# A change to a kernel

A Trainium2 kernel in Tile. Each change is traced through the code before it is run; then its result is given, and at the end why.

## The inputs

From the reference program:

~~~python
D_MODEL = 1024
BATCH = 1
SEQ = 1024
DEPTH = 2
CHUNK = 64
N_META = 16
EPS = 1e-6
GLA_HEADS = 4
GLA_DV = D_MODEL // 2 // GLA_HEADS
GLA_DK = GLA_DV // 2
GLA_LOWRANK = 16
GLA_TAU = 16.0
FOX_DH = 64
FOX_HEADS = D_MODEL // 2 // FOX_DH
Q_BLOCK = 128
FORGET_BIAS_INIT = 4.0
D_FF = 128 * (-(-8 * D_MODEL // (3 * 128)))
CONV_W = 3
GLA_WIDTH = GLA_HEADS * GLA_DV
FOX_WIDTH = FOX_HEADS * FOX_DH
MIX_WIDTH = GLA_WIDTH + FOX_WIDTH
IN_SIZES = (GLA_HEADS * GLA_DK, GLA_HEADS * GLA_DK, GLA_WIDTH, GLA_WIDTH, GLA_LOWRANK,
            FOX_WIDTH, FOX_WIDTH, FOX_WIDTH, FOX_HEADS)
N_IN = sum(IN_SIZES)
kernel_name = "hymba_style_gla_fox_convffn_streaming"
_drawn_inputs = setup_inputs
def setup_inputs(seed: int = 0) -> dict:
    key = jax.random.key(seed)
    ks = jax.random.split(key, 16)
    def nrm(k, shape, scale):
        return jax.random.normal(k, shape, jnp.float32) * scale
    return {
        'x': nrm(ks[0], (BATCH, SEQ, D_MODEL), 1.0),
        'meta_tokens': nrm(ks[1], (N_META, D_MODEL), 1.0),
        'attn_norm': 1.0 + nrm(ks[2], (DEPTH, D_MODEL), 0.02),
        'w_in': nrm(ks[3], (DEPTH, D_MODEL, N_IN), D_MODEL ** -0.5),
        'w_alpha_up': nrm(ks[4], (DEPTH, GLA_LOWRANK, GLA_HEADS * GLA_DK), GLA_LOWRANK ** -0.5),
        'b_alpha': nrm(ks[5], (DEPTH, GLA_HEADS * GLA_DK), 0.1),
        'b_forget': FORGET_BIAS_INIT + nrm(ks[6], (DEPTH, FOX_HEADS), 0.5),
        'gla_norm': 1.0 + nrm(ks[7], (DEPTH, GLA_WIDTH), 0.02),
        'fox_norm': 1.0 + nrm(ks[8], (DEPTH, FOX_WIDTH), 0.02),
        'w_out': nrm(ks[9], (DEPTH, MIX_WIDTH, D_MODEL), MIX_WIDTH ** -0.5),
        'ffn_norm': 1.0 + nrm(ks[10], (DEPTH, D_MODEL), 0.02),
        'w_up': nrm(ks[11], (DEPTH, D_MODEL, 2 * D_FF), D_MODEL ** -0.5),
        'conv_w': nrm(ks[12], (DEPTH, CONV_W, 2 * D_FF), CONV_W ** -0.5),
        'conv_b': nrm(ks[13], (DEPTH, 2 * D_FF), 0.02),
        'w_down': nrm(ks[14], (DEPTH, D_FF, D_MODEL), D_FF ** -0.5),
        'final_norm': 1.0 + nrm(ks[15], (D_MODEL,), 0.02),
    }
def setup_inputs(seed=0):
    import zlib
    import numpy as np
    out = dict(_drawn_inputs(seed))
    spreads = {}
    factors = {'gla_norm': 5.837,
     'fox_norm': 3.224,
     'ffn_norm': 3.241,
     'conv_b': 3.03,
     'final_norm': 2.872}
    for name, (base, spread) in spreads.items():
        noise = np.random.default_rng([zlib.crc32(name.encode()), seed]).standard_normal(out[name].shape)
        drawn = base * np.exp(spread * noise) if base else spread * noise
        out[name] = __import__('jax').numpy.asarray(drawn.astype(out[name].dtype))
    for name, factor in factors.items():
        out[name] = (out[name] * factor).astype(out[name].dtype)
    return out
~~~

## The kernel

This version passes the check below. Parts that the changes do not touch are left out, as marked.

~~~python
from contextlib import ExitStack
import numpy as np
import concourse.bass as bass
import concourse.tile as tile
from concourse import mybir
from concourse._compat import with_exitstack
from concourse.masks import make_identity
F32 = mybir.dt.float32
F32R = mybir.dt.float32r
BF16 = mybir.dt.bfloat16
AF = mybir.ActivationFunctionType
ALU = mybir.AluOpType
AX = mybir.AxisListType
PSUM = bass.MemoryType.PSUM
DRAM = bass.MemoryType.DRAM
D = 1024
SEQ = 1024
DEPTH = 2
META = 16
T = META + SEQ
KD = D // 128
NFF = 22
EPS = 1e-6
BIG = 3.0e38
CH = [(0, 400), (400, 384), (784, 256)]
CH_LAST = [(14, 386), (400, 384), (784, 256)]
# ... lines 27 to 32 stand in the diff
V_AN, V_FN, V_BA, V_CW, V_CB, V_GN, V_XN, V_BF = 0, 8, 16, 18, 150, 194, 198, 202
NV = 203
V_FIN = DEPTH * NV
FGROUPS = [(0, 4), (4, 4), (8, 4), (12, 4), (16, 3), (19, 3)]
NSPLIT = 4
# ... lines 38 to 43 stand in the diff
        return ids
    def drop(self, ids):
# ... lines 46 to 52 stand in the diff
        return Slot(t, id)
    def put(self, *slots):
        for s in slots:
            self.free.append(s.id)
class Slot:
    def __init__(self, t, id):
        self.t, self.id = t, id
    def __getitem__(self, i):
        return self.t[i]
class PsumTags:
    def __init__(self, tags):
        self.tags = tags
    def tile(self, shape, dtype, tag, name):
        pool, bufs = self.tags[tag]
        return pool.tile(shape, dtype, tag=tag, name=name, bufs=bufs)
class Work:
    def __init__(self):
        self.q, self.left, self.boxes, self.debt = [], 0.0, [], 0.0
    def after(self, box):
        i = self.boxes.index(box) + 1
        return self.boxes[i] if i < len(self.boxes) else None
    def add(self, gen, cost):
        self.q.append(gen)
        self.left += cost
    def run(self, us):
        us += self.debt
        while us > 0 and self.q:
            try:
                c = next(self.q[0])
# ... lines 82 to 91 left out
class Kern:
    def __init__(self, ctx, tc, hT0, wm, wd, vec, wau, out):
        self.tc, self.nc, self.ctx = tc, tc.nc, ctx
        self.hT0, self.wm, self.wd, self.wau_d, self.out = hT0, wm, wd, wau, out
        nc = self.nc
        nc.scalar.preload_act_table_set("natural_log_exp_and_others")
        c = ctx.enter_context(tc.tile_pool(name="consts", bufs=1))
        self.vec = c.tile([128, V_FIN + 8], F32, name="vec")
        nc.scalar.dma_start(self.vec[:], vec)
        self.ident = c.tile([128, 128], F32, name="ident")
        make_identity(nc, self.ident[:])
# ... lines 103 to 108 left out
        self.wp = ctx.enter_context(tc.tile_pool(name="w", bufs=3))
        self.slots = Slots()
        self.slots.add(ctx.enter_context(tc.tile_pool(name="slots", bufs=1)), NSLOT, "s")
        dp = ctx.enter_context(tc.tile_pool(name="dr", bufs=1, space=DRAM))
        self.hd = [dp.tile([128, T], F32, name=f"hd{k}") for k in range(KD)]
        self.mixd = [dp.tile([128, T], F32, name=f"mixd{k}") for k in range(KD)]
        self.ogd = [dp.tile([128, T], F32, name=f"ogd{k}") for k in range(4)]
        self.cd = dp.tile([8, T], F32, name="cd")
        self.later = []
        self.att = False
    def v(self, lyr, off, i=0, rows=slice(None)):
        o = lyr * NV + off + i
        return self.vec[rows, o:o + 1]
    def weights(self, src, slots=None):
        nc = self.nc
        nk = src.shape[1]
        parts = []
        if slots:
            HI, LO = slots
        for k0 in range(0, nk, 4):
            n = min(4, nk - k0)
            raw = self.wp.tile([128, 4, 128], F32, tag="raw", name="raw", bufs=4)
            nc.sync.dma_start(raw[:, :n, :], src[:, k0:k0 + n, :])
            if slots:
                hi, lo = HI[:, k0:k0 + 4, :], LO[:, k0:k0 + 4, :]
            else:
                hi = self.wp.tile([128, 4, 128], F32R, tag="hi", name="hi")
                lo = self.wp.tile([128, 4, 128], F32R, tag="lo", name="lo")
            nc.scalar.copy(hi[:, :n, :], raw[:, :n, :])
            eng = nc.gpsimd if self.att else nc.vector
            eng.tensor_tensor(out=lo[:, :n, :], in0=raw[:, :n, :], in1=hi[:, :n, :].bitcast(F32), op=ALU.subtract)
            for k in range(n):
                parts.append((hi[:, k, :], lo[:, k, :]))
        return parts
    def narrow_weights(self, src):
        nc = self.nc
        parts = []
        for k0 in range(0, src.shape[1], 4):
            raw = self.wp.tile([128, 4, 128], F32, tag="raw", name="raw", bufs=4)
            nc.sync.dma_start(raw[:], src[:, k0:k0 + 4, :])
            both = self.wp.tile([128, 4, 128], F32R, tag="hi", name="both")
            nc.scalar.copy(both[:, :, 0:64], raw[:, :, 0:64])
            nc.vector.tensor_tensor(out=both[:, :, 64:128], in0=raw[:, :, 0:64],
                                    in1=both[:, :, 0:64].bitcast(F32), op=ALU.subtract)
            parts += [both[:, k, :] for k in range(4)]
        return parts
    def stream(self, tiles):
        ahead = None
        for i, (src, f) in enumerate(tiles):
            w = ahead if ahead is not None else self.weights(src)
# ... lines 159 to 167 left out
        todo, self.later = self.later, []
        for f in todo:
            f()
    def unit(self, pp, box, src, ks, xs, c0, n, evac, before=None):
# ... lines 172 to 189 left out
    def add_tile(self, work, pp, src, xs, chunks, evac, ks=range(KD), w=None, before=None):
        box = {"src": src, "work": work}
        if w is not None:
            box["w"] = w
        work.boxes.append(box)
        for j, (c0, n) in enumerate(chunks):
            work.add(self.unit(pp, box, src, ks, xs, c0, n, evac, (before or {}).get(j)), len(ks) * 3 * mm_us(n))
# ... lines 197 to 203 left out
        for (c0, n), ps in zip(chunks, pss):
# ... lines 205 to 220 left out
    def norm_feed(self, nm, k, h, c0, n, add=None):
# ... lines 222 to 230 left out
    def norm_square(self, nm, h, c0, n, add=None):
        nc = self.nc
        first = c0 not in nm["fed"]
# ... lines 234 to 237 left out
        else:
            sq = nm["tp"].tile([128, 400], F32, tag="sq", name="sq", bufs=2)
            nc.scalar.activation(sq[:, :n], h, AF.Square)
            (add or nc.gpsimd).tensor_tensor(out=acc, in0=acc, in1=sq[:, :n], op=ALU.add)
    def norm_scale(self, nm, pp, c0, n, tag="mm"):
        nc = self.nc
        r = nm["r"][:, c0:c0 + n]
        if c0 not in nm["done"]:
            nm["done"].add(c0)
            ps = pp.tile([128, 512], F32, tag=tag, name="ssq")
            nc.tensor.matmul(ps[:, :n], self.ones[:], r, start=True, stop=True)
            tp = nm["tp"]
            vv = tp.tile([128, 400], F32, tag="vv", name="vv", bufs=1)
            y0 = tp.tile([128, 400], F32, tag="y0", name="y0", bufs=1)
            a = tp.tile([128, 400], F32, tag="ra", name="ra", bufs=1)
            nc.vector.tensor_scalar(out=vv[:, :n], in0=ps[:, :n], scalar1=1.0 / D, scalar2=EPS,
                                    op0=ALU.mult, op1=ALU.add)
            self.rsqrt(r, vv[:, :n], y0[:, :n], a[:, :n], nm.pop("pin", False))
        return r
    def split(self, hi, lo, src, scale=None):
        nc = self.nc
        if scale is None:
            nc.scalar.copy(hi, src)
            nc.vector.tensor_tensor(out=lo, in0=src, in1=hi.bitcast(F32), op=ALU.subtract)
        else:
            nc.scalar.mul(hi, src, scale)
            nc.vector.scalar_tensor_tensor(out=lo, in0=src, scalar=scale, in1=hi.bitcast(F32),
                                           op0=ALU.mult, op1=ALU.subtract)
# ... lines 266 to 272 left out
    def head(self, tiles, pp, nm, feed):
        s = self.slots
        held, w, waiting = [], [], []
# ... lines 276 to 280 left out
        for j, (c0, n) in enumerate(CH):
            for t, (src, evac) in enumerate(tiles):
# ... lines 283 to 312 left out
                waiting.append((evac, ps, c0, n))
# ... lines 314 to 320 left out
    def gla_products(self, lyr, p, gp, pp, nm, g):
        nc = self.nc
        s = self.slots
        rs = lambda c0, n: self.norm_scale(nm, pp, c0, n)
# ... lines 325 to 335 left out
        def ev_v(hh):
            def ev(ps, c0, n):
                vt = gp.tile([128, 400], F32, tag="vt", name="vt", bufs=3)
# ... lines 339 to 343 left out
    def gv_store(self, gv, gvm, hh):
        nc = self.nc
        def st(t0, nt, src, meta):
# ... lines 347 to 350 left out
        return st
    def to_natural(self, pp, src, c0, n, store):
        nc = self.nc
        t0, t1 = CTILES[[c for c, _ in CH].index(c0)]
        tr = pp.tile([128, 4, 128], F32, tag="tr", name="tr")
        off, meta = 0, t0 == 0
        if meta:
            nc.tensor.transpose(tr[0:META, 3, :], src[:, 0:META], self.ident[:])
            off, t0 = META, 1
        for j in range(t1 - t0):
            nc.tensor.transpose(tr[:, j, :], src[:, off + 128 * j:off + 128 * j + 128], self.ident[:])
        store(t0, t1 - t0, tr[:, :t1 - t0, :], False)
        if meta:
            store(0, 1, tr[0:META, 3, :], True)
    def gla_decay(self, lyr, p, gp, pp, g):
        nc = self.nc
        rem, gk = g["rem"], g["gk"]
        A = gp.tile([128, T], F32, tag="A", name="A")
        B = gp.tile([128, T], F32, tag="B", name="B")
        for c0, n in CH:
            z = pp.tile([128, 512], F32, tag="S", name="z")
# ... lines 372 to 375 left out
        nc.vector.tensor_tensor_scan(out=A[:], data0=self.reset[:], data1=B[:], initial=0.0,
                                     op0=ALU.mult, op1=ALU.add)
        Ar = A[:, META:T].rearrange("p (c t) -> p c t", t=64)
        Br = B[:, META:T].rearrange("p (c t) -> p c t", t=64)
        nc.vector.tensor_tensor(out=Br, in0=Ar[:, :, 63:64].to_broadcast([128, 16, 64]), in1=Ar,
                                op=ALU.subtract)
        nc.vector.tensor_tensor(out=B[:, 0:META], in0=A[:, META - 1:META].to_broadcast([128, META]),
                                in1=A[:, 0:META], op=ALU.subtract)
# ... lines 384 to 386 left out
        nc.vector.tensor_tensor(out=gk[:, :T], in0=gk[:, :T], in1=B[:], op=ALU.mult)
    def gla_steps(self, lyr, p, gp, pp, g, fill):
        nc = self.nc
        gk, gq, gv, gvm, dec = g["gk"], g["gq"], g["gv"], g["gvm"], g["dec"]
        S = None
        tail = []
        for (c0, n), (t0, t1) in zip([(0, META), (META, 384)] + CH[1:], [(0, 1), (1, 4)] + CTILES[1:]):
            nt = t1 - t0
            rows = META if t0 == 0 else 128
            kd = gp.tile([128, 3, 128], F32, tag="kd", name="kd", bufs=2)
            tr = pp.tile([128, 4, 128], F32, tag="tr", name="tr")
            for j in range(nt):
                nc.tensor.transpose(tr[:rows, j, :], gk[:, c0 + 128 * j:c0 + 128 * j + rows], self.ident[:])
            nc.vector.tensor_copy(kd[:rows, :nt, :], tr[:rows, :nt, :])
            fill(0.5)
            chunks = [(0, 0, META, None)] if t0 == 0 else \
                [(j, 64 * b, 64 * b + 64, 2 * (t0 - 1 + j) + b) for j in range(nt) for b in range(2)]
            o = [pp.tile([128, 4, 128], F32, tag=("av", "tr")[hh], name="o") for hh in range(2)]
            us = []
            ub = {}
            for j, r0, r1, c in chunks:
                if r0 not in ub:
                    ub[r0] = pp.tile([128, 4, 128], F32, tag="S", name="u")
                u = ub[r0][:, j, :]
                us.append(u)
                for hh in range(2):
                    val = gvm[:, hh, :] if t0 == 0 else gv[hh][r0:r1, t0 - 1 + j, :]
# ... lines 414 to 416 left out
            for u, (j, r0, r1, c) in zip(us, chunks):
# ... lines 418 to 420 left out
                else:
                    nc.vector.scalar_tensor_tensor(out=Sn[:], in0=S[:], scalar=dec[:, c:c + 1],
                                                   in1=u, op0=ALU.mult, op1=ALU.add)
                S = Sn
                q0 = c0 + 128 * j + r0
                for hh in range(2):
                    nc.tensor.matmul(o[hh][r0:r1, j, :], gq[64 * hh:64 * hh + 64, q0:q0 + r1 - r0],
                                     S[64 * hh:64 * hh + 64, :], start=True, stop=True)
                fill(0.3)
            ons = []
            for hh in range(2):
                ps = o[hh][:rows, :nt, :]
                sq = gp.tile([128, 3, 128], F32, tag="osq", name="osq")
                nc.scalar.activation(sq[:rows, :nt, :], ps, AF.Square)
                vv = gp.tile([128, 3], F32, tag="ovv", name="ovv", bufs=2)
                nc.vector.tensor_reduce(out=vv[:rows, :nt], in_=sq[:rows, :nt, :], axis=AX.X, op=ALU.add)
                nc.vector.tensor_scalar(out=vv[:rows, :nt], in0=vv[:rows, :nt], scalar1=1.0 / 128,
                                        scalar2=EPS, op0=ALU.mult, op1=ALU.add)
                y0 = gp.tile([128, 3], F32, tag="oy", name="oy", bufs=2)[:rows, :nt]
                a = gp.tile([128, 3], F32, tag="oa", name="oa", bufs=2)[:rows, :nt]
                self.rsqrt(y0, vv[:rows, :nt], y0, a)
                on = gp.tile([128, 3, 128], F32, tag="on", name="on", bufs=2)
                nc.vector.tensor_tensor(out=on[:rows, :nt, :], in0=ps,
                                        in1=y0.unsqueeze(2).to_broadcast([rows, nt, 128]), op=ALU.mult)
                ons.append(on)
            fill(3.0)
            for hh in range(2):
                tr = pp.tile([128, 4, 128], F32, tag="tr", name="tr")
                for j in range(nt):
                    nc.tensor.transpose(tr[:, j, :rows], ons[hh][:rows, j, :], self.ident[:rows, :rows])
                og = gp.tile([128, 384], F32, tag="og", name="og", bufs=2)
                nc.scalar.mul(og[:, :n], tr[:].rearrange("p a b -> p (a b)")[:, :n],
                              self.v(lyr, V_GN, 2 * p + hh))
                nc.gpsimd.dma_start(self.ogd[2 * p + hh][:, c0:c0 + n], og[:, :n])
            fill(0.7)
        self.slots.put(gk, gq, *gv)
    def fox_products(self, lyr, p, work, sp, pp, nm, q):
# ... lines 458 to 473 stand in the diff
                nc.scalar.copy(qA[e][own, cs], t[own])
                nc.gpsimd.tensor_tensor(out=qA[e][oth, cs], in0=t[own], in1=qA[e][own, cs].bitcast(F32),
# ... lines 476 to 511 stand in the diff
            nc.vector.tensor_scalar(out=e, in0=x, scalar1=-87.0, scalar2=None, op0=ALU.max)
            nc.scalar.activation(e, e, AF.Exp, scale=-1.0)
            nc.scalar.activation(y, e, AF.Ln, bias=self.ones[:, 0:1])
            nc.scalar.activation(y, y, AF.Exp, scale=-1.0)
            nc.vector.tensor_tensor(out=og, in0=x, in1=og, op=ALU.mult)
            nc.vector.scalar_tensor_tensor(out=e, in0=e, scalar=1.0, in1=y, op0=ALU.add, op1=ALU.mult)
            nc.vector.scalar_tensor_tensor(out=y, in0=e, scalar=-2.0, in1=y, op0=ALU.add, op1=ALU.mult)
            to = e if dst is None else dst[:, c0:c0 + n]
            nc.vector.scalar_tensor_tensor(out=to, in0=y, scalar=-1.0, in1=og, op0=ALU.mult, op1=ALU.mult)
# ... lines 521 to 543 stand in the diff
                                           op0=ALU.add, op1=ALU.min, accum_out=m[:rows, ci:ci + 1])
            Ss.append((S, n))
        nch = len(Ss)
# ... lines 547 to 553 stand in the diff
        if nch > 1:
            nc.vector.tensor_reduce(out=den, in_=d3[:rows, :nch], axis=AX.X, op=ALU.add)
# ... lines 556 to 611 stand in the diff
                                       in1=den[:rows, :nt], op0=ALU.mult, op1=ALU.mult)
        nc.vector.tensor_reduce(out=vv, in_=sq[:rows, :nt], axis=AX.X, op=ALU.add)
        nc.vector.tensor_tensor(out=vv, in0=vv, in1=d2, op=ALU.add)
        fl = (lambda x: x) if nt == 2 else (lambda x: x[:, 0, :])
        self.rsqrt(fl(y0), fl(vv), fl(y0), fl(a), scale=1.0 / 64)
        for ti in range(nt):
            nc.vector.tensor_tensor(out=on[:rows, ti], in0=f[:rows, ti],
                                    in1=y0[:, ti, :].unsqueeze(2).to_broadcast([rows, 2, 64]), op=ALU.mult)
# ... lines 620 to 645 stand in the diff
        def at(slot, kind, f):
            due.setdefault((slot, kind), []).append(f)
        def run(slot, kind):
            for f in due.pop((slot, kind), ()):
                f()
        for n in range(len(steps) + 8):
            if p_next < 5 and n == starts[p_next]:
                work.drain()
                if 0 < p_next < 4:
                    self.fox_free(qs[p_next - 1])
                work = plan(p_next)
                p_next += 1
            fill_us = work.left / max(starts[p_next] - n, 1)
            for kind in ('av0', 'T0'):
                run(n, kind)
            if n < len(steps):
# ... lines 662 to 676 stand in the diff
                if ti == len(tiles) - 1:
                    st[e] = {}
                with self.tc.high_priority(8):
                    Ps = self.fox_scores(e, i, qs[p], cbs[p][e], st["den"][:rows, ti, e:e + 1], ap, pp)
                if i:
                    self.fox_mask(cbs[p][e], i - 1)
                self.fox_schedule(lyr, at, n, p, e, ti, i, tiles, Ps, st, qs[p], ap, pp, mix3)
            parts = [c for c in "12" if (n, "av" + c) in due or (n, "T" + c) in due]
            work.run(fill_us / (1 + len(parts)))
            run(n, "store")
            run(n, "fold")
            for c in parts:
                run(n, "av" + c)
                run(n, "T" + c)
                work.run(fill_us / (1 + len(parts)))
        work.drain()
# ... lines 693 to 699 stand in the diff
        PT = st[e]
# ... lines 701 to 709 stand in the diff
            at(n + 2, f"T{ci}", T_(ci, P))
        if ti == len(tiles) - 1:
            PT["nch"] = len(Ps)
        if ti:
            return
# ... lines 715 to 721 stand in the diff
            st["on"] = self.fox_fold(tiles, st["avs"], st["den"], ap, pp)
        def store():
            self.fox_store(lyr, p, tiles, st["on"], ap, pp, mix3() if p == 3 else None)
        for ci in range(PT["nch"]):
# ... lines 726 to 732 stand in the diff
                tc.tile_pool(name=f"aps1{lyr}", bufs=1, space=PSUM, reuse_waits="tile") as pp1, \
# ... lines 734 to 739 stand in the diff
                self.reset = gp.tile([128, T], BF16, name="reset")
                nc.gpsimd.memset(self.reset[:], 1.0)
                nc.gpsimd.memset(self.reset[:, 0:1], 0.0)
                nc.gpsimd.memset(self.reset[:, META:T].rearrange("p (c t) -> p c t", t=64)[:, :, 0:1], 0.0)
                self.wau = gp.tile([16, DEPTH, 256], F32, name="wau")
                nc.gpsimd.dma_start(self.wau[:], self.wau_d)
                rem = gp.tile([128, T], F32, tag="rem", name="rem")
                lc = gp.tile([128, T], F32, tag="A", name="lc")
                lr = slice(32, 40)
                def ev_rem(ps, c0, n):
                    r = self.norm_scale(nm, pp, c0, n)
                    t = gp.tile([40, 400], F32, tag="rt", name="rt", bufs=2)[:, :n]
                    nc.scalar.copy(t, ps[64:104])
                    nc.vector.tensor_tensor(out=t, in0=ps[0:40], in1=t, op=ALU.add)
# ... lines 754 to 757 left out
                    if c0 + n == T:
                        nc.vector.tensor_tensor_scan(out=lc[lr, :], data0=self.ones[lr, 0:1].to_broadcast([8, T]),
                                                     data1=rem[lr, :], initial=0.0, op0=ALU.mult, op1=ALU.add)
                        nc.gpsimd.dma_start(self.cd[:], lc[lr, :])
                work = Work()
                add = lambda tiles: [self.add_tile(work, pp, src, nm["x"], CH, ev) for src, ev in tiles]
                g = [{"rem": rem}, {"rem": rem}]
                tiles = [(self.wm[lyr, M_REM], ev_rem)] + self.gla_products(lyr, 0, gp, pp, nm, g[0])
                self.head(tiles[:3], pp, nm, fd)
                if fd:
                    fd["end"]()
                add(tiles[3:])
                work.drain()
                self.flush()
                add(self.gla_products(lyr, 1, gp, pp, nm, g[1]))
                self.gla_steps(lyr, 0, gp, pp, g[0], lambda us: work.run(us * 1.6))
                work.drain()
                self.flush()
                self.fox_products(lyr, 0, work, gp, pp, nm, qs[0])
# ... lines 777 to 784 stand in the diff
                    w = Work()
                    if p < 0:
                        return w
                    if p < 3:
                        self.fox_products(lyr, p + 1, w, ap, pp, nm, qs[p + 1])
                        self.gr_products(lyr, p, w, ap, pp, nm)
                    elif p == 3:
                        land = box["land"] = [s.get(F32, f"h{k}") for k in range(KD - 1)]
                        for k in (4, 5, 0, 1, 2):
                            nc.gpsimd.dma_start(land[k][:, :T], self.mixd[k][:])
                        self.gr_products(lyr, 3, w, ap, pp, nm, land[3])
                    elif p == 4:
                        land = box["land"]
                        for c0, n in reversed(CH):
                            nc.gpsimd.dma_start(land[6][:, c0:c0 + n], self.mixd[6][:, c0:c0 + n])
                        for x in nm["x"]:
                            s.put(*x)
                        s.put(nm["r"])
                        mix = box["mix"] = [(s.get(F32R, f"mh{k}"), s.get(F32R, f"ml{k}")) for k in range(KD)]
                        hT = box["hT"] = land + [s.get(F32, "h7")]
                        ready = self.weights(self.wm[lyr, M_WO])
                        def split(j):
                            c0, n = CH[j]
                            for k in KORD:
                                self.split(mix[k][0][:, c0:c0 + n], mix[k][1][:, c0:c0 + n], land[k][:, c0:c0 + n])
                            for m in range(NSPLIT):
                                nc.gpsimd.dma_start(hT[m][:, c0:c0 + n], hsrc[m][:, c0:c0 + n])
                        split(2)
                        for m in range(NSPLIT):
                            def ev(ps, c0, n, m=m):
                                h = hT[m][:, c0:c0 + n]
                                nc.vector.tensor_tensor(out=h, in0=ps, in1=h, op=ALU.add)
                            first = {} if m else {"w": ready, "before": {0: lambda: split(1), 1: lambda: split(0)}}
                            self.add_tile(w, pp, self.wm[lyr, M_WO + m], mix, chunks[::-1], ev, ks=KORD, **first)
                    return w
# ... lines 820 to 825 stand in the diff
        nc = self.nc
        def tile_of(m, k0):
            def ev(ps, c0, n):
                h = hT[m][:, c0:c0 + n]
                nc.vector.tensor_tensor(out=h, in0=ps, in1=h, op=ALU.add)
                self.norm_feed(nm, m, h, c0, n)
            return (self.wm[lyr, M_WO + m][:, k0:KD, :],
                    lambda w: self.dense3(pp, w, mix[k0:], chunks, ev))
        return [tile_of(m, KD - 1 if m < NSPLIT else 0)
                for m in sorted(range(KD), key=lambda m: (m % NSPLIT, -m))]
    def ffn_tiles(self, lyr, nm, hT, pp, fp, chunks, dchunks, acts):
        tc, nc, s = self.tc, self.nc, self.slots
        o0 = dchunks[0][0]
        cur = {}
        def conv(j, half, w):
            idx = j + NFF * half
            hb = fp.tile([128, T + 2], F32, tag="hb", name="hb", bufs=2)
            if o0 == 0:
                nc.vector.memset(hb[:, 0:2], 0.0)
            def ev(ps, c0, n):
                nc.vector.tensor_tensor(out=hb[:, 2 + c0:2 + c0 + n], in0=ps,
                                        in1=self.norm_scale(nm, pp, c0, n), op=ALU.mult)
            self.dense3(pp, w, nm["x"], chunks, ev)
            t = s.get(F32, "cv")
            cw = lambda i: self.v(lyr, V_CW, 44 * i + idx)
            o = t[:, o0:T]
            nc.scalar.activation(o, hb[:, 2 + o0:2 + T], AF.Identity, scale=cw(2),
                                 bias=self.v(lyr, V_CB, idx))
            for i in (1, 0):
                nc.vector.scalar_tensor_tensor(out=o, in0=hb[:, i + o0:i + T], scalar=cw(i), in1=o,
                                               op0=ALU.mult, op1=ALU.add)
            return t
        def up_u(j):
            def f(w):
                cur[j] = conv(j, 0, w)
            return (self.wm[lyr, M_UP + 2 * j], f)
        def up_g(j):
            def f(w):
                u, g = cur.pop(j), conv(j, 1, w)
                uo, go = u[:, o0:T], g[:, o0:T]
                nc.scalar.activation(go, go, AF.Silu)
                nc.vector.tensor_tensor(out=uo, in0=uo, in1=go, op=ALU.mult)
                ah, al = s.get(F32R, "ah"), s.get(F32R, "al")
                self.split(ah[:, o0:T], al[:, o0:T], uo)
                s.put(u, g)
                acts[j] = (ah, al)
                if j == NFF - 1:
                    for x in nm["x"]:
                        s.put(*x)
                    s.put(nm["r"])
                    self.preload = tc.keep_in_program_order(
                        nc.scalar.preload_act_table_set("natural_log_exp_and_others"))
            return (self.wm[lyr, M_UP + 2 * j + 1], f)
        def down(g0, ng, m):
            def f(w):
                def ev(ps, c0, n):
                    h = hT[m][:, c0:c0 + n]
                    nc.vector.tensor_tensor(out=h, in0=ps, in1=h, op=ALU.add)
                self.dense3(pp, w, [acts[j] for j in range(g0, g0 + ng)], CH_DOWN if o0 else dchunks, ev)
                if m == KD - 1:
                    for j in range(g0, g0 + ng):
                        s.put(*acts.pop(j))
            return (self.wd[lyr, m][:, g0:g0 + ng, :], f)
        ups = lambda a, b: [f(j) for j in range(a, b) for f in (up_u, up_g)]
        tiles = ups(0, 4)
# ... lines 891 to 898 left out
    def down_last(self, lyr, hT, pp, dchunks, acts, at_end, es):
        nc, s = self.nc, self.slots
        g0, ng = FGROUPS[-1]
        w, held = [], []
        for m in range(KD):
            if m % 2 == 0:
                pair = [s.get(F32R, "wl", (128, 2, 4, 128), es) for _ in range(2)]
                held += pair
            w.append(self.weights(self.wd[lyr, m][:, g0:g0 + ng, :], [x[:, m % 2, :, :] for x in pair]))
        nxt = at_end()
        a = [acts[j] for j in range(g0, g0 + ng)]
        for c0, n in dchunks:
            for m in range(KD):
# ... lines 912 to 915 left out
                nc.vector.tensor_tensor(out=h, in0=ps[:, :n], in1=h, op=ALU.add)
                final = nxt["gain"] is None
                self.norm_feed(nxt, m, h, c0, n, nc.vector if final and c0 + n == T else None)
                if not final:
                    nc.sync.dma_start(self.hd[m][:, c0:c0 + n], h)
                elif m == 3 and c0 != dchunks[0][0]:
                    self.norm_scale(nxt, pp, *before)
                    if c0 + n < T:
                        self.final(nxt, hT, pp, *before, pool=4)
            if final and c0 + n == T:
                self.norm_scale(nxt, pp, c0, n)
# ... lines 927 to 929 left out
        for x in a:
            s.put(*x)
        s.put(*held)
        return nxt
    def final(self, nm, hT, pp, c0, n, pool=3):
# ... lines 935 to 950 left out
    def run(self):
        tc, nc, s = self.tc, self.nc, self.slots
        nm = self.norm_begin(None, lambda k: self.v(0, V_AN, k))
        def feed(src):
            land = [s.get(F32, "hin") for _ in range(KD)]
            part = lambda j, k: (land[k][:, CH[j][0]:sum(CH[j])], *CH[j])
# ... lines 957 to 966 left out
        for lyr in range(DEPTH):
            last = lyr == DEPTH - 1
            chunks = CH_LAST if last else CH
            mix, hT = self.attention(lyr, nm, hsrc, chunks, feed)
            with tc.tile_pool(name=f"dps{lyr}", bufs=8, space=PSUM, reuse_waits="tile") as pp, \
                    tc.tile_pool(name=f"dense{lyr}", bufs=1, reuse_waits="tile") as fp:
# ... lines 973 to 975 left out
                src, f = tiles[-1]
# ... lines 977 to 1002 left out
def layout(x, meta_tokens, attn_norm, w_in, w_alpha_up, b_alpha, b_forget, gla_norm, fox_norm, w_out,
           ffn_norm, w_up, conv_w, conv_b, w_down, final_norm):
    hT0 = np.concatenate([meta_tokens, x[0]], axis=0).T.reshape(KD, 128, T)
    gq, gk, gv, gr, glr, fq, fk, fv, ff = np.split(w_in, np.cumsum([256, 256, 512, 512, 16, 512, 512, 512]), axis=2)
# ... lines 1007 to 1010 left out
    wm = cols.reshape(DEPTH, KD, 128, N_M, 128).transpose(0, 3, 2, 1, 4)
# ... lines 1012 to 1015 left out
        for off, a in ((V_AN, attn_norm[l]), (V_FN, ffn_norm[l]), (V_BA, b_alpha[l]),
                       (V_CW, conv_w[l].reshape(-1)), (V_CB, conv_b[l]), (V_GN, gla_norm[l]),
                       (V_XN, fox_norm[l])):
# ... lines 1019 to 1025 left out
def kernel(**inputs):
# ... lines 1027 to 1031 left out
    for name, a in layout(**{k: np.asarray(v) for k, v in inputs.items()}).items():
        a = np.ascontiguousarray(a)
        arrays[f"in_{name}_dram"] = a
        args.append(nc.dram_tensor(f"in_{name}_dram", a.shape, mybir.dt.from_np(a.dtype), kind="ExternalInput").ap())
    for i, (shape, dtype) in enumerate(_OUTS):
        dt = mybir.dt.from_np(np.dtype(dtype))
        args.append(nc.dram_tensor(f"out_{i}_dram", shape, dt, kind="ExternalOutput").ap())
# ... lines 1039 to 1043 left out
~~~

## The check

Each version is built for the chip and then run in the instruction-level simulator with its race detector on. The run must end, and the outputs must be finite and agree with the reference within bounds. A version can fail by a data race, a semaphore race, a deadlock, NaN or inf, wrong values, a read of memory that it has not written, or a refusal by the build. The simulator fills memory that was never written with NaN and refuses most reads of bytes that still belong to an earlier tile. Tile gives a tile its slot at its first write; tiles of one tag take their slots in the order in which the code first writes them, while other ready work may be reordered; a deadlock over slots is found when the kernel is built. The race detector takes semaphore waits and drains, with what follows from them, as order. Queue order serves between TensorE's matmuls and transposes, except in the row-tile case below; on another engine it does not order a compute instruction's write after an earlier compute instruction's read, whatever the distance. It also counts as data races, when nothing orders them, two engines on one PSUM bank and 32-partition quadrant, reads included; two matmuls from different row tiles of one tiling mode into one bank and quadrant; and two Pool instructions in which different Q7 cores both read or both write the same 16 partitions, the cores being counted from each operand's start partition. A wait on an engine's compute instruction covers its earlier compute instructions. Most reads of SBUF or PSUM bytes last written under another tensor's name are refused, padding included.

## Change 1, to the kernel above

~~~diff
--- before.py
+++ after.py
@@ -27,6 +27,10 @@
 CH_OUT = [(16, 384), (400, 384), (784, 256)]
 CH_DOWN = [(16, 512), (528, 512)]
 CTILES = [(0, 4), (4, 7), (7, 9)]
+CH_FOX = [(0, 384), (384, 384), (768, 272)]
+NT, SHORT = 8, 16
+P_BUFS = 5
+SCORES = [(0, 512), (512, 512), (1024, SHORT)]
 NSLOT = 33
 M_GK, M_GQ, M_GV, M_GR, M_REM, M_FQ, M_FK, M_FV, M_WO, M_UP = 0, 2, 4, 8, 12, 13, 17, 21, 25, 33
 N_M = M_UP + 2 * NFF
@@ -38,6 +42,7 @@
 class Slots:
     def __init__(self):
         self.free = []
+        self.lent = []
     def add(self, pool, n, prefix):
         ids = [(pool, f"{prefix}{i}") for i in range(n)]
         self.free += ids
@@ -46,7 +51,7 @@
         for i in ids:
             self.free.remove(i)
     def get(self, dtype, name, shape=(128, T), first=()):
-        id = next((i for i in self.free if i in first), self.free[0])
+        id = next((i for i in self.free if i in first), None) or next(i for i in self.free if i not in self.lent)
         self.free.remove(id)
         pool, tag = id
         t = pool.tile(list(shape), dtype, tag=tag, name=name)
@@ -458,16 +463,16 @@
         nc = self.nc
         s = self.slots
         xs = nm["x"]
-        rs = lambda c0, n: self.norm_scale(nm, pp, c0, n)
+        rs = lambda c0, n: nm["r"][:, c0:c0 + n]
         q["qA"] = qA = [s.get(F32R, f"qA{e}") for e in range(2)]
         q["kA"] = kA = [s.get(F32R, f"kA{e}") for e in range(2)]
-        q["kB"] = kB = s.get(F32R, "kB")
-        q["V"] = V = [s.get(F32R, f"V{e}", (128, 8, 2, 64)) for e in range(2)]
-        q["Vm"] = Vm = self.vmp.tile([META, 2, 2, 64], F32R, tag="Vm", name="Vm", bufs=2)
+        q["kL"] = kL = [s.get(F32R, f"kL{e}", first=s.lent) for e in range(2)]
+        q["V"] = V = [s.get(F32R, f"V{e}", (128, NT, 2, 64)) for e in range(2)]
+        q["Vm"] = Vm = self.vmp.tile([SHORT, 2, 2, 64], F32R, tag="Vm", name="Vm", bufs=2)
         lo, hi = slice(0, 64), slice(64, 128)
         def ev_q(ps, c0, n):
             cs = slice(c0, c0 + n)
-            t = sp.tile([128, 400], F32, tag="vt", name="qt", bufs=3)[:, :n]
+            t = sp.tile([128, 400], F32, tag="vt", name="qt", bufs=self.vt_bufs)[:, :n]
             nc.vector.scalar_tensor_tensor(out=t, in0=ps, scalar=-0.125, in1=rs(c0, n),
                                            op0=ALU.mult, op1=ALU.mult)
             for e, (own, oth) in enumerate(((lo, hi), (hi, lo))):
@@ -476,36 +481,41 @@
                                         op=ALU.subtract)
         def ev_k(ps, c0, n):
             cs = slice(c0, c0 + n)
-            t = sp.tile([128, 400], F32, tag="vt", name="kt", bufs=3)[:, :n]
+            t = sp.tile([128, 400], F32, tag="vt", name="kt", bufs=self.vt_bufs)[:, :n]
             nc.vector.tensor_tensor(out=t, in0=ps, in1=rs(c0, n), op=ALU.mult)
             nc.scalar.copy(kA[0][:, cs], t)
-            nc.gpsimd.tensor_tensor(out=kB[:, cs], in0=t, in1=kA[0][:, cs].bitcast(F32), op=ALU.subtract)
+            nc.gpsimd.tensor_tensor(out=kL[0][:, cs], in0=t, in1=kA[0][:, cs].bitcast(F32), op=ALU.subtract)
             if c0 + n == T:
-                for to, x, own in ((kA[1], hi, hi), (kA[1], lo, hi), (kA[0], hi, lo)):
-                    nc.sync.dma_start(to[x, :T].bitcast(F32), kA[0][own, :T].bitcast(F32))
-        def st_v(t0, nt, src, meta):
+                for k in (kA, kL):
+                    for to, x, own in ((k[1], hi, hi), (k[1], lo, hi), (k[0], hi, lo)):
+                        nc.sync.dma_start(to[x, :T].bitcast(F32), k[0][own, :T].bitcast(F32))
+        def natural(vt, c0, n):
+            nt, t0, short = n // 128, c0 // 128, n % 128
+            tr = pp.tile([128, 4, 128], F32, tag="tr", name="tr")
+            for j in range(nt):
+                nc.tensor.transpose(tr[:, j, :], vt[:, 128 * j:128 * j + 128], self.ident[:])
+            if short:
+                nc.tensor.transpose(tr[0:SHORT, 3, :], vt[:, 128 * nt:n], self.ident[:])
             for e in range(2):
-                if meta:
-                    x, h_, l_ = src[:, 64 * e:64 * e + 64], Vm[:, e, 0, :], Vm[:, e, 1, :]
-                else:
-                    x = src[:, :, 64 * e:64 * e + 64]
-                    h_, l_ = V[e][:, t0 - 1:t0 - 1 + nt, 0, :], V[e][:, t0 - 1:t0 - 1 + nt, 1, :]
-                self.split(h_, l_, x)
+                d = slice(64 * e, 64 * e + 64)
+                self.split(V[e][:, t0:t0 + nt, 0, :], V[e][:, t0:t0 + nt, 1, :], tr[:, :nt, d])
+                if short:
+                    self.split(Vm[:, e, 0, :], Vm[:, e, 1, :], tr[0:SHORT, 3, d])
         def ev_v(ps, c0, n):
-            vt = sp.tile([128, 400], F32, tag="vt", name="vt", bufs=3)
+            vt = sp.tile([128, 400], F32, tag="vt", name="vt", bufs=self.vt_bufs)
             nc.vector.tensor_tensor(out=vt[:, :n], in0=ps, in1=rs(c0, n), op=ALU.mult)
-            self.later.append(lambda: self.to_natural(pp, vt, c0, n, st_v))
+            self.later.append(lambda: natural(vt, c0, n))
         for m, ev in ((M_FQ + p, ev_q), (M_FK + p, ev_k), (M_FV + p, ev_v)):
-            self.add_tile(work, pp, self.wm[lyr, m], xs, CH, ev)
+            self.add_tile(work, pp, self.wm[lyr, m], xs, CH_FOX, ev)
     def fox_free(self, q):
-        self.slots.put(*q["qA"], *q["kA"], q["kB"], *q["V"])
+        self.slots.put(*q["qA"], *q["kA"], *q["kL"], *q["V"])
     def gr_products(self, lyr, h, work, ap, pp, nm, dst=None):
         nc = self.nc
         def ev(ps, c0, n):
             og = ap.tile([128, 400], F32, tag="gog", name="gog", bufs=2)
             nc.sync.dma_start(og[:, :n], self.ogd[h][:, c0:c0 + n])
             e = ap.tile([128, 400], F32, tag="ge", name="ge", bufs=1)
-            x = ap.tile([128, 400], F32, tag="vt", name="gx", bufs=3)[:, :n]
+            x = ap.tile([128, 400], F32, tag="vt", name="gx", bufs=self.vt_bufs)[:, :n]
             nc.vector.tensor_tensor(out=x, in0=ps, in1=self.norm_scale(nm, pp, c0, n), op=ALU.mult)
             e, og = e[:, :n], og[:, :n]
             y = ap.tile([128, 400], F32, tag="gy", name="gy", bufs=1)[:, :n]
@@ -521,23 +531,24 @@
             if dst is None:
                 nc.gpsimd.dma_start(self.mixd[h][:, c0:c0 + n], e)
         self.add_tile(work, pp, self.wm[lyr, M_GR + h], nm["x"], CH, ev)
+    @staticmethod
+    def rows_of(i):
+        return SHORT if i == NT else 128
     def fox_scores(self, e, i, q, cb, den, ap, pp):
         nc = self.nc
-        rows = META if i == 0 else 128
-        q0 = 0 if i == 0 else META + 128 * (i - 1)
-        own = slice(64 * e, 64 * e + 64)
-        qs = slice(q0, q0 + rows)
-        kend = META + 128 * i
+        rows = self.rows_of(i)
+        qs = slice(128 * i, 128 * i + rows)
+        kend = 128 * i + rows
         m = ap.tile([128, 3], F32, tag="m", name="m", bufs=4)
         Ss = []
-        for c0, n in CH:
+        for c0, n in SCORES:
             if c0 >= kend:
                 break
             k1 = min(c0 + n, kend)
             n = k1 - c0
             S = pp.tile([128, 512], F32, tag="S", name="S")
             nc.tensor.matmul(S[:rows, :n], q["qA"][e][:, qs], q["kA"][e][:, c0:k1], start=True, stop=False)
-            nc.tensor.matmul(S[:rows, :n], q["qA"][e][own, qs], q["kB"][own, c0:k1], start=False, stop=True)
+            nc.tensor.matmul(S[:rows, :n], q["qA"][e][:, qs], q["kL"][e][:, c0:k1], start=False, stop=True)
             ci = len(Ss)
             nc.vector.tensor_tensor_reduce(out=S[:rows, :n], in0=S[:rows, :n], in1=cb[:rows, c0:k1],
                                            scale=1.0, scalar=(BIG if ci == 0 else m[:rows, ci - 1:ci]),
@@ -547,7 +558,10 @@
         Ps = []
         d3 = den if nch == 1 else ap.tile([128, 3], F32, tag="d3", name="d3", bufs=4)
         for ci, (S, n) in enumerate(Ss):
-            P = ap.tile([128, 400], F32, tag="P", name="P", bufs=7)
+            if ci < 2:
+                P = ap.tile([128, 512], F32, tag="P", name="P", bufs=P_BUFS)
+            else:
+                P = ap.tile([SHORT, SHORT], F32, tag="Ps", name="Ps", bufs=2)
             nc.scalar.activation(P[:rows, :n], S[:rows, :n], AF.Exp, scale=-1.0, bias=m[:rows, nch - 1:nch],
                                  accum_out=(den if nch == 1 else d3[:rows, ci:ci + 1]))
             Ps.append(P)
@@ -556,56 +570,49 @@
         return Ps
     def fox_transposes(self, i, ci, P, PT, qoff, pp):
         nc = self.nc
-        rows = META if i == 0 else 128
-        t0, t1 = CTILES[ci]
-        t1 = min(t1, i + 1)
-        off = 0
+        rows = self.rows_of(i)
+        id_ = self.ident[:rows, :rows]
         tr = pp.tile([128, 4, 128], F32, tag="tr", name="tr")
-        if t0 == 0:
-            off, t0 = META, 1
-        nt = t1 - t0
+        if ci == 2:
+            nc.tensor.transpose(tr[:SHORT, 0, :rows], P[:rows, :SHORT], id_)
+            self.split(PT[2][:, 0, :], PT[2][:, 1, :], tr[:SHORT, 0, :rows])
+            return
+        nt = min(4 * ci + 4, i + 1, NT) - 4 * ci
         for j in range(nt):
-            nc.tensor.transpose(tr[:, j, :], P[:, off + 128 * j:off + 128 * j + 128], self.ident[:])
-        if off:
-            nc.tensor.transpose(tr[:META, 3, :rows], P[:rows, 0:META], self.ident[:rows, :rows])
-        if nt:
-            self.split(PT[ci][:, :nt, 0, qoff:qoff + 128], PT[ci][:, :nt, 1, qoff:qoff + 128], tr[:, :nt, :])
-        if off:
-            self.split(PT["m"][:, 0, qoff:qoff + rows], PT["m"][:, 1, qoff:qoff + rows], tr[:META, 3, :rows])
+            nc.tensor.transpose(tr[:, j, :rows], P[:rows, 128 * j:128 * j + 128], id_)
+        qs = slice(qoff, qoff + rows)
+        self.split(PT[ci][:, :nt, 0, qs], PT[ci][:, :nt, 1, qs], tr[:, :nt, :rows])
     def fox_av(self, e, tiles, q, PT, avs, pp, part):
         nc = self.nc
         if part == 0:
             PT["av"] = pp.tile([128, 256], F32, tag="av", name="av")
         av = PT["av"]
         last = tiles[-1]
-        rows = META if last == 0 else 128
-        width = rows * len(tiles)
-        t0, t1 = CTILES[part]
-        for t in range(t0, min(t1, last + 1)):
+        width = self.rows_of(last) * len(tiles)
+        for t in range(4 * part, min(4 * part + 4, last + 1)):
             a = 0 if t <= tiles[0] else 128
             for i in range(2):
-                if t == 0:
-                    w, x = q["Vm"][:, e, :, :], PT["m"][:, i, a:width]
+                if t == NT:
+                    w, x = q["Vm"][:, e, :, :], PT[2][:, i, :]
                 else:
-                    w = q["V"][e][:, t - 1, :, :]
-                    x = PT[part][:, t - max(t0, 1), i, a:width]
+                    w, x = q["V"][e][:, t, :, :], PT[part][:, t - 4 * part, i, a:width]
                 nc.tensor.matmul(av[:, a:width], w.rearrange("p a b -> p (a b)"), x,
                                  start=(t == 0 and i == 0), stop=(t == last and i == 1))
-        if last < t1:
+        if last < 4 * part + 4:
             nc.scalar.copy(avs[:, e, :width], av[:, :width])
     def fox_fold(self, tiles, avs, den, ap, pp):
         nc = self.nc
         nt = len(tiles)
-        rows = META if tiles[0] == 0 else 128
+        rows = self.rows_of(tiles[0])
         fo = pp.tile([128, 2, 2, 2, 64], F32, tag="av", name="fo")
         for ti in range(nt):
             for e in range(2):
                 nc.tensor.transpose(fo[:rows, ti, e].rearrange("p a b -> p (a b)"),
                                     avs[:, e, rows * ti:rows * ti + rows], self.ident[:])
-        f = ap.tile([128, 2, 2, 64], F32, tag="ff", name="ff", bufs=1)
+        f = ap.tile([128, 2, 2, 64], F32, tag="ff", name="ff", bufs=2)
         nc.scalar.copy(f[:rows, :nt], fo[:rows, :nt, :, 0])
         nc.vector.tensor_tensor(out=f[:rows, :nt], in0=fo[:rows, :nt, :, 1], in1=f[:rows, :nt], op=ALU.add)
-        on = sq = ap.tile([128, 2, 2, 64], F32, tag="fon", name="fon", bufs=1)
+        on = sq = ap.tile([128, 2, 2, 64], F32, tag="ff", name="fon", bufs=2)
         nc.scalar.activation(sq[:rows, :nt], f[:rows, :nt], AF.Square)
         vv, d2, y0, a = (ap.tile([128, 2, 2], F32, tag=f"f{x}", name=f"f{x}", bufs=2)[:rows, :nt] for x in "vdya")
         nc.vector.scalar_tensor_tensor(out=d2, in0=den[:rows, :nt], scalar=64.0 * EPS,
@@ -620,26 +627,26 @@
         return on
     def fox_store(self, lyr, p, tiles, on, ap, pp, mix):
         nc = self.nc
-        rows = META if tiles[0] == 0 else 128
+        rows = self.rows_of(tiles[0])
         n = rows * len(tiles)
         tr = pp.tile([128, 4, 128], F32, tag="tr", name="tr")
         trf = tr[:].rearrange("p a b -> p (a b)")
         for ti in range(len(tiles)):
             nc.tensor.transpose(trf[:, rows * ti:rows * ti + rows],
                                 on[:rows, ti].rearrange("p a b -> p (a b)"), self.ident[:rows, :rows])
-        c0 = 0 if tiles[0] == 0 else META + 128 * (tiles[0] - 1)
+        c0 = 128 * tiles[0]
         if mix is not None:
             self.split(mix[0][:, c0:c0 + n], mix[1][:, c0:c0 + n], trf[:, :n], self.v(lyr, V_XN, p))
             return
-        st = ap.tile([128, 256], F32, tag="fst", name="fst", bufs=1)
+        st = ap.tile([128, 256], F32, tag="ff", name="fst", bufs=2)
         nc.scalar.mul(st[:, :n], trf[:, :n], self.v(lyr, V_XN, p))
         nc.gpsimd.dma_start(self.mixd[4 + p][:, c0:c0 + n], st[:, :n])
     def fox(self, lyr, ap, pp, qs, plan, mix3):
         nc = self.nc
-        groups = ((7, 8), (5, 6), (3, 4), (1, 2), (0,))
+        groups = ((8,), (6, 7), (4, 5), (2, 3), (0, 1))
         steps = [(p, g, e, ti) for p in range(4) for g in range(5) for e in range(2)
                  for ti in reversed(range(len(groups[g])))]
-        first = [steps.index((p, 0, 0, 1)) for p in range(4)]
+        first = [steps.index((p, 0, 0, 0)) for p in range(4)]
         starts = [f + 4 for f in first] + [first[3] + 8, len(steps) + 8]
         cbs, state, due = {}, {}, {}
         work, p_next = plan(-1), 0
@@ -662,15 +669,15 @@
                 p, g, e, ti = steps[n]
                 tiles = groups[g]
                 i = tiles[ti]
-                rows = META if i == 0 else 128
-                if g == 0 and e == 0 and ti == 1:
+                rows = self.rows_of(i)
+                if g == 0 and e == 0:
                     if p:
                         self.slots.put(*cbs[p - 1])
                     cbs[p] = [self.slots.get(F32, "cb") for _ in range(2)]
                     for x in range(2):
                         nc.sync.dma_start(cbs[p][x][:, :T],
                                           self.cd[2 * p + x:2 * p + x + 1, :].to_broadcast([128, T]))
-                        self.fox_mask(cbs[p][x], 8)
+                        self.fox_mask(cbs[p][x], NT)
                 if e == 0 and ti == len(tiles) - 1:
                     state[p, g] = {"den": ap.tile([128, 2, 2], F32, tag="den", name="den", bufs=3)}
                 st = state[p, g]
@@ -693,7 +700,7 @@
         self.slots.put(*cbs[3])
         self.fox_free(qs[3])
     def fox_mask(self, cb, i):
-        rows, q0 = (META, 0) if i == 0 else (128, META + 128 * (i - 1))
+        rows, q0 = self.rows_of(i), 128 * i
         x = cb[:rows, q0:q0 + rows]
         self.nc.gpsimd.tensor_tensor(out=x, in0=x, in1=self.mask[:rows, :rows], op=ALU.add)
     def fox_schedule(self, lyr, at, n, p, e, ti, i, tiles, Ps, st, q, ap, pp, mix3):
@@ -701,9 +708,10 @@
         def T_(ci, P):
             def f():
                 if ti == len(tiles) - 1 and ci == 0:
-                    for key, sh in (("m", [META, 2, 256]), (0, [128, 3, 2, 256]),
-                                    (1, [128, 3, 2, 256]), (2, [128, 2, 2, 256])):
-                        PT[key] = ap.tile(sh, F32R, tag=f"PT{key}", name=f"PT{key}", bufs=1)
+                    for key in range(2):
+                        PT[key] = ap.tile([128, 4, 2, 256], F32R, tag=f"PT{key}", name=f"PT{key}", bufs=1)
+                    if i == NT:
+                        PT[2] = ap.tile([SHORT, 2, SHORT], F32R, tag="PT2", name="PT2", bufs=1)
                 self.fox_transposes(i, ci, P, PT, 128 * ti, pp)
             return f
         for ci, P in enumerate(Ps):
@@ -715,7 +723,7 @@
         def av(ci):
             def f():
                 if e == 0 and ci == 0:
-                    st["avs"] = ap.tile([128, 2, 256], F32, tag="avs", name="avs", bufs=2)
+                    st["avs"] = ap.tile([128, 2, 256], F32, tag="avs", name="avs", bufs=1)
                 self.fox_av(e, tiles, q, PT, st["avs"], pp, ci)
             return f
         def fold():
@@ -726,7 +734,7 @@
             at(n + 3, f"av{ci}", av(ci))
         if e == 1:
             at(n + 4, "fold", fold)
-            at(n + 6, "store", store)
+            at(n + (8 if tiles[0] == NT else 6), "store", store)
     def attention(self, lyr, nm, hsrc, chunks, feed):
         tc, nc, s = self.tc, self.nc, self.slots
         with tc.tile_pool(name=f"aps{lyr}", bufs=2, space=PSUM, reuse_waits="tile") as pp2, \
@@ -734,6 +742,7 @@
                 tc.tile_pool(name=f"vm{lyr}", bufs=2, reuse_waits="tile") as self.vmp:
             pp = PsumTags({"mm": (pp2, 2), "S": (pp1, 3), "tr": (pp2, 2), "av": (pp1, 1)})
             qs = [{} for _ in range(4)]
+            self.vt_bufs = 3
             with tc.tile_pool(name=f"gla{lyr}", bufs=1, reuse_waits="tile") as gp:
                 nm["tp"] = gp
                 fd = feed(self.wm[lyr, M_REM])
@@ -777,8 +786,10 @@
                 self.gla_steps(lyr, 1, gp, pp, g[1], lambda us: work.run(us * 1.3))
                 work.drain()
                 self.flush()
-            self.att = True
-            with tc.tile_pool(name=f"att{lyr}", bufs=2, reuse_waits="tile") as ap:
+            self.att, self.vt_bufs = True, 2
+            with tc.tile_pool(name=f"att{lyr}", bufs=2, reuse_waits="tile") as ap, \
+                    tc.tile_pool(name=f"lent{lyr}", bufs=1, reuse_waits="tile") as lp:
+                s.lent = s.add(lp, 2, f"a{lyr}_")
                 box = {}
                 KORD = (4, 5, 0, 1, 2, 3, 6)
                 def plan(p):
@@ -820,6 +831,8 @@
                 self.fox(lyr, ap, pp, qs, plan, lambda: box["mix"][KD - 1])
             for m in range(NSPLIT, KD):
                 nc.sync.dma_start(box["hT"][m][:, chunks[0][0]:T], hsrc[m][:, chunks[0][0]:T])
+                s.drop(s.lent)
+                s.lent = []
         self.att = False
         return box["mix"], box["hT"]
     def wout_tiles(self, lyr, mix, hT, pp, chunks, nm):
~~~

### Trace

1. Hunks in order.
 - Constants: `CH_FOX`, `NT, SHORT = 8, 16`, `P_BUFS = 5`, `SCORES`.
 - `Slots`: new `lent`; `get` avoids lent ids unless they are in `first`.
 - `fox_products`: `kB` becomes `kL[0..1]`, V is tiled from token 0, `Vm` holds the last 16 tokens, `natural` is new, tag "vt" takes `self.vt_bufs`, and `rs` reads `nm["r"]` directly.
 - `fox_scores`: blocks at 128*i, chunks of 512, second matmul over 128 rows. P is [128,512] with 5 bufs, plus tag "Ps".
 - `fox_transposes`, `fox_av`, `fox_fold`, `fox_store`: new indices; "ff" with 2 bufs holds f, fon and fst.
 - `fox`: groups `((8,), (6, 7), (4, 5), (2, 3), (0, 1))`.
 - `fox_schedule`: PT keys 0, 1, 2; "avs" goes from 2 bufs to 1; the store of tile 8 moves to n+8.
 - `attention`: `vt_bufs` 3 then 2, pool `lent`, `drop` in the last loop.

2. Slot ids. Is there always a non-lent id? x and r hold 17. At plan(0), qs[0] holds 8 and cb holds 2, so 27; qA, kA and V take 6, so 33 = `NSLOT`, while kL takes the two lent ids. plan(1): qs[0] is freed, 17+6+2 = 25, plus 8 is 33. plan(2): qs[1] is freed with its lent ids, 17+8+2 = 27, plus 6 is 33. plan(3): 25 plus 7 is 32. plan(4): 6+2+7 = 15, plus 17 is 32. It closes.

3. `drop` stands inside `for m in range(NSPLIT, KD)`. The first trip removes the two ids, which are free after `self.fox_free(qs[3])`; the later trips drop an empty list. mix and hT never use lent ids. It closes.

4. kL contents. kL[0] is written for every column by three chunks ending at 768+272 = 1040 = T. The DMAs then fill kL[1] from the high half and kL[0][hi] from the low half, the read of the high half being traced before its overwrite. The product is (qhi+qlo)(khi+klo). Both operands span 128 partitions, so the half-row tile disappears. It closes.

5. `natural`: n = 384 gives tiles 0-2 and 3-5; n = 272 gives tiles 6, 7 and a 16-row rest into `tr[0:SHORT, 3, :]`. V has 8 tiles, all written, and Vm is written for both e. `nm["r"]` is complete, because `ev_rem` called `norm_scale` for each of CH before this work. It closes. Where `later` is flushed inside `unit` is left out, so the effect of two "vt" buffers there is not judged.

6. Scores. Tile 8 has kend 1040 and three chunks (512, 512, 16). Tiles 7 to 4 have two chunks and tiles 3 to 0 have one, so both tiles of each pair have equal counts. An S tile is one 2 KiB bank. Bufs for mm, S, tr, av are 2+3+2+1 = 8 banks. P at step n: one left from n-2 (its T1 comes later), two from n-1, two new, so 5 = `P_BUFS`. It closes.

7. PT coverage, pair (4, 5): tile 5 fills t = 4, 5 at columns 128-255 and tile 4 fills t = 4 at columns 0-127. `fox_av` takes a = 0 for t = 4 and a = 128 for t = 5. Pair (0, 1) likewise. Tile 8 reads 16 columns of PT[0] and PT[1] and the [16,16] parts of PT[2]. Nothing unwritten is read.

8. Masks. Block NT is masked at g == 0, e == 0 for both heads, then each step masks i-1 after its scores. 16x16 is used for tile 8. It closes.

9. Schedule within one p, steps counted from 0: (8,) has steps 0, 1; (6,7) has 2-5; (4,5) has 6-9; (2,3) has 10-13; (0,1) has 14-17. Av runs at n+3 of the ti = 0 step and fold at n+4 of the e = 1 step. Group 0: av at 3 and 4, fold at 5; the next av is at 3+3 = 6. Group 1: av at 6 and 8, fold at 9; the next av is at 10. Inside one p each fold precedes the next av.

10. Passage to the next p. The last step of (0,1) with e = 1 is 17, so its fold is at 21. The next p's tile 8 with e = 0 is step 18, so its `at(n + 3, f"av{ci}", av(ci))` also falls at 21. Is the order inside n = 21 harmless? The loop runs `for kind in ('av0', 'T0')` first, then the scores, then `run(n, "store")` and `run(n, "fold")`, then the parts av1, T1, av2, T2.

11. Tag "av" has one buffer: `"av": (pp1, 1)`. At n = 21, av0 of the new tile 8 makes and writes a new `av` with its matmuls for t = 0..3. The copy out is guarded by `if last < 4 * part + 4`; with last = 8 this is false for part 0 (4) and part 1 (8) and true for part 2 (12). So the final access to this `av` is the copy in av2, traced after the fold. The fold's `fo` is of the same tag and is first written after that `av`; tile order within a tag is fixed, so `fo` cannot get the bank until that copy has run.

12. What does the copy need? `nc.scalar.copy(avs[:, e, :width], av[:, :width])` is the first write of the new p's `avs`, now `bufs=1`. The single slot belongs to the `avs` of group (0,1), whose last readers are the fold's transposes `avs[:, e, rows * ti:...]` into `fo`.

13. The circle: `fo`'s transposes wait for the "av" bank; the bank waits for the av2 copy; the copy waits for the "avs" slot; that slot waits for `fo`'s transposes. Reordering cannot break it, as each link is a slot release or the first-write order of a tag. Could the old `avs` be free earlier? Its only readers are in that fold. With two "avs" buffers the copy would not need the old slot, so the third link comes from this change.

14. Does the old grouping show the same meeting? There group 0 was a pair, so its e = 0 av fell at step 19+3 = 22, after the fold at 21. The new single-tile first group moves it to 21.

15. Remaining places. "ff" at n = 23: store reads the old `on` and writes st, then fold writes f and on; each slot's last reader is already traced. For p = 3 the tile 8 store is at first+1+8 = first+9, after plan(4) at first+8 makes mix. SBUF in the attention pools: lent adds 8320 bytes, while P, PT, avs, vt and ff give back about 7.5 KB, so the growth is small; the total cannot be formed.

16. Weighing: the circle of steps 11 to 13 is met at the first passage p = 0 to p = 1, on every schedule, while slots are assigned at build. No other fault was established. The forecast is that the build finds a deadlock over the "av" and "avs" slots.

Verdict before the run: it deadlocks (chance of passing: 4 in 100).

### Result

The version deadlocked.

~~~text
DeadlockException: Deadlock detected!
Tile h7_6328 (needed by I-7111, InstDMACopy from kernel.py::833) is waiting for a slot of tag 's15' of pool 'slots' (bufs=1); all of that tag's slots are held by xl7_117.
Tile cb_4461 (needed by I-4463, InstDMACopy from kernel.py::678) is waiting for a slot of tag 's25' of pool 'slots' (bufs=1); all of that tag's slots are held by cb_3255.
Tile cb_4462 (needed by I-4465, InstDMACopy from kernel.py::678) is waiting for a slot of tag 's26' of pool 'slots' (bufs=1); all of that tag's slots are held by cb_3256.
Tile fo_3491 (needed by I-3492, InstMatmult from kernel.py::610) is waiting for a slot of tag 'av' of pool 'aps10' (bufs=1); all of that tag's slots are held by av_3450.
Tile avs_3449 (needed by I-3538, InstTensorCopy from kernel.py::602) is waiting for a slot of tag 'avs' (without tag= or offset=, a tile's tag is its name) of pool 'att0' (bufs=1); all of that tag's slots are held by avs_3241.
Tile PT0_3585 (needed by I-3592, InstTensorCopy from kernel.py::265) is waiting for a slot of tag 'PT0' (without tag= or offset=, a tile's tag is its name) of pool 'att0' (bufs=1); all of that tag's slots are held by PT0_3459.
Tile PT1_3586 (needed by I-3654, InstTensorCopy from kernel.py::265) is waiting for a slot of tag 'PT1' (without tag= or offset=, a tile's tag is its name) of pool 'att0' (bufs=1); all of that tag's slots are held by PT1_3460.
Tile tr_3668 (needed by I-3669, InstMatmult from kernel.py::582) is waiting for a slot of tag 'tr' (without tag= or offset=, a tile's tag is its name) of pool 'aps0' (bufs=2); all of that tag's slots are held by tr_3587, tr_3649.
Tile P_3687 (needed by I-3688, InstActivation from kernel.py::565) is waiting for a slot of tag 'P' (without tag= or offset=, a tile's tag is its name) of pool 'att0' (bufs=5); all of that tag's slots are held by P_3479, P_3481, P_3604, P_3606, P_3685.
[cut]
~~~

## Trying a fix

Steps 10 to 13 found it. fo_3491 is the fold's tile, kept off "av" by av_3450; that tile's copy, I-3538, needs avs_3449, whose slot avs_3241 holds until the fold. The message is cut; the cb, PT, tr and P entries likely follow. The fold must be traced before 'av0'.

~~~diff
--- before.py
+++ after.py
@@ -664,5 +664,5 @@
                 p_next += 1
             fill_us = work.left / max(starts[p_next] - n, 1)
-            for kind in ('av0', 'T0'):
+            for kind in ('store', 'fold', 'av0', 'T0'):
                 run(n, kind)
             if n < len(steps):
@@ -691,6 +691,4 @@
             parts = [c for c in "12" if (n, "av" + c) in due or (n, "T" + c) in due]
             work.run(fill_us / (1 + len(parts)))
-            run(n, "store")
-            run(n, "fold")
             for c in parts:
                 run(n, "av" + c)
~~~

At n = 21 `fo` is now first written before the new `av`, so the fold reads the old `avs` and frees both slots. Its inputs were traced by slot 20. The store still precedes the fold at n = 23, which two "ff" buffers need, and plan(4) still precedes the first store into mix. No space is added. The open risks are the unseen flush with two "vt" buffers and races hidden by the deadlock. Chance of passing: 77 in 100.

The patched version passed the check.

The patched version passes, so the circle is gone and no second fault showed in the check; it was not run on a chip. The patch cures the fault and keeps change 1 whole. It gives up placing `'av0'` and the scores ahead of the store and fold, in every slot. That "two "ff" buffers need" the store before the fold at 23 is not shown: `st` would merely follow. No other printed place needs mending.

## Why change 1 failed

The rule is the check's and Tile's: tiles of one tag are first written in the order of the code, so two one-slot tags can hold each other up. At the passage to the next p, two things kept these lines apart before the change. The first group was a pair, so its first `'av0'` came at 22, a slot after the last fold. With two "avs" buffers, the copy out would not have needed the slot that this fold still reads.

On a chip. The build stops while the instructions are being ordered, so no program exists and nothing reaches a chip.

The trace in hindsight. Steps 10 to 13 decided it, and they hold: the meeting at 21, the single "av" bank, the copy made only in part 2, and `avs` at `bufs=1`. Step 14 recounts too.

Step 16's "first passage p = 0 to p = 1" is likely; the message gives layer 0 pools but no p. Step 5 left the "vt" flush open because its lines are left out, and step 15 left the SBUF total unformed. The failing result does not settle the "vt" flush; the pass of the patched version, which changes neither the "vt" buffers nor any tile size, settles both for the check.

To carry over. When a buffer count is cut or a software-pipelined schedule is regrouped, lay out the slots at the wrap from one outer pass to the next. Check whether a new tile in a shared one-slot tag is first written before the old consumer, while its own release needs the buffer that this consumer still holds.
